# Hybrid transformer layer: adaptive modulation, latent attention, pooling, gates, output LayerNorm

A Trainium2 kernel in Tile, and a series of changes to it. Each change is traced through the code, then its result is given.

The kernel builds one Python list `J` of `Job` objects, and `execute` turns it into an unrolled order of events: DMA of weights into `raw` tiles, `convert` into an fp32r pair `hi`/`lo`, and the `fn` that issues the matmuls. The projection of the modulated input runs in four passes over the contraction chunks (`KGROUPS`), with partial sums parked in the `tok` tiles and, where `seeds` holds, copied back into PSUM banks by the seed jobs. `weave` mixes the jobs that compute the modulation, attention, pooling and gates in between. Features, partial results and late operands share tag `C`, short-lived tiles tag `W`, and weights the tags `raw`, `hi` and `lo`. Tile orders engines through the dependencies of these tiles and gives a tile a slot when it is first written, in code order within a tag.

## The inputs

The reference program's inputs, by name, type and shape:

~~~text
x: float32 [1, 256, 2048]
c: float32 [1, 2048]
positions: int32 [1, 256]
w_ada: float32 [1, 2048, 6144]
b_ada: float32 [1, 6144]
w_in: float32 [1, 2048, 9280]
b_gates: float32 [1, 4096]
q_norm_g: float32 [1, 512]
w_q_b: float32 [1, 512, 3072]
kv_norm_g: float32 [1, 512]
w_kv_b: float32 [1, 512, 4096]
w_mla_o: float32 [1, 2048, 2048]
w_pool_g: float32 [1, 4, 256, 256]
pool_scale: float32 [1, 1024]
w_pool_o: float32 [1, 1024, 2048]
w_out: float32 [1, 2048, 2048]
ln_g: float32 [1, 2048]
ln_b: float32 [1, 2048]
~~~

## The kernel

This version passes the check below. Parts that the changes do not touch are left out, as marked.

~~~python
import math
from contextlib import ExitStack
import concourse.bass as bass
import concourse.tile as tile
from concourse import mybir
from concourse.masks import make_identity
from concourse._compat import with_exitstack
F32 = mybir.dt.float32
F32R = mybir.dt.float32r
I32 = mybir.dt.int32
AF = mybir.ActivationFunctionType
ALU = mybir.AluOpType
P = 128
D = 2048
S = 256
KT = D // P
H = 16
DN = 128
DR = 64
DQ = DN + DR
DV = 128
RANK = 512
RK = RANK // P
POOL_WINDOWS = (2, 4, 8, 16)
PAD = 16
RMS_EPS = 1e-6
LN_EPS = 1e-5
ALPHA = 2.0 ** 0.25
UNIT = 2048
HALF = UNIT // 2
RAWB = 5
LEAD = {5: 2, 8: 2}
HB = 4
NCHUNK = 27
NW = 8
TAIL = 20
TAIL_STEPS = ((2, 0), (3, 1))
TC = 1536
SPIN = (54, 26, 8, 10, 8, 2, 2)
ROWS = (3, 7, 11, 15)
WQ = 6
WA = (0.05, 0.0, 0.0, 0.0)
WB = (0.85, 0.85, 0.85, 0.8)
N0, N1, P0, P1, M0, M1 = 0.13, 0.5, 0.35, 0.8, 0.84, 0.92
NEG = -3.0e38
ROPE = 0.04
NPO = (2, 2, 2, 2, 2, 2, 2, 0)
ORD = ((0, 0), (1, 1), (2, 2), (3, 3))
CB = 512
GA = ((0, 0.1, 0.7),)
GM = ((1, 0.05, 0.5), (2, 0.55, 0.9))
GO = ((3, 0.05, 0.7),)
OFF_QKV = 0
OFF_KPE = 1024
OFF_MG = 1088
OFF_PI = 3136
OFF_PG = 4160
OFF_G = 5184
def seeds(name, cb, k0):
    return k0 > 2 or k0 == 2 and cb % 2 == 1
KGROUPS = ((0, 2), (2, 3), (5, 5), (10, 6))
ADA = (((2, 3),), ((5, 3), (8, 2)), ((10, 2), (12, 4)))
@with_exitstack
def hybrid_layer(
    ctx: ExitStack,
# ... lines 66 to 69 left out
):
    nc = tc.nc
    V, A, T, G = nc.vector, nc.scalar, nc.tensor, nc.gpsimd
# ... lines 73 to 76 left out
    const = ctx.enter_context(tc.tile_pool(name="const", bufs=1))
    stage = ctx.enter_context(tc.tile_pool(name="stage", bufs=2))
    chunk = ctx.enter_context(tc.tile_pool(name="chunk", bufs=NCHUNK))
    work = ctx.enter_context(tc.tile_pool(name="work", bufs=2))
    psum = ctx.enter_context(tc.tile_pool(name="psum", bufs=4, space=bass.MemoryType.PSUM))
    psum2 = ctx.enter_context(tc.tile_pool(name="psum2", bufs=4, space=bass.MemoryType.PSUM))
    def bank():
        return psum.tile([P, 512], F32, tag="ps", name="ps")
    def sums():
        return psum2.tile([P, 512], F32, tag="ps2", name="ps2")
    def wk(n, name, dt=F32):
        return work.tile([P, 512], dt, tag="W", name=name, bufs=NW)[:, :n]
    def ck(dt=F32, shape=(P, 4, S), name="ck"):
        return chunk.tile(list(shape), dt, tag="C", name=name)
    def split(src, hi, lo):
        A.activation(hi, src, AF.Copy)
        V.tensor_tensor(lo, src, hi.bitcast(F32), op=ALU.subtract)
    def mm3(ps, wh, wl, xh, xl, first, last):
        T.matmul(ps, lhsT=wh, rhs=xh, start=first, stop=False, skip_group_check=True)
        T.matmul(ps, lhsT=wh, rhs=xl, start=False, stop=False, skip_group_check=True)
        T.matmul(ps, lhsT=wl, rhs=xh, start=False, stop=last, skip_group_check=True)
    def mm3t(ps, xh, xl, wh, wl, first, last):
        T.matmul(ps, lhsT=xh, rhs=wh, start=first, stop=False, skip_group_check=True)
        T.matmul(ps, lhsT=xl, rhs=wh, start=False, stop=False, skip_group_check=True)
        T.matmul(ps, lhsT=xh, rhs=wl, start=False, stop=last, skip_group_check=True)
    class Raw:
        def __init__(self, pieces, parts):
            self.pieces, self.left, self.tile = pieces, parts, None
        def fetch(self):
            self.tile = stage.tile([P, UNIT], F32, tag="raw", name="raw", bufs=RAWB)
            for dst, src in self.pieces(self.tile):
                nc.sync.dma_start(dst, src)
    class Job:
        def __init__(self, fn, raw=None, view=None, pool=None, stacked=False):
            self.fn, self.raw, self.view, self.pool, self.pair = fn, raw, view, pool, None
            self.stacked, self.barrier, self.lead = stacked, False, 0
        def convert(self):
            src = self.view(self.raw.tile)
            n = math.prod(src.shape[1:])
            if self.pool == "C":
                hi, lo = [ck(F32R, shape=(P, HALF), name=n) for n in ("wh", "wl")]
            else:
                hi, lo = [stage.tile([P, HALF], F32R, tag=n, name=n, bufs=HB) for n in ("hi", "lo")]
            if self.stacked:
                w = hi[:, :2 * n].rearrange("p (a h b) -> p a h b", a=src.shape[1], h=2)
                split(src, w[:, :, 0, :], w[:, :, 1, :])
                self.pair = (w.rearrange("p a h b -> p a (h b)"),)
            else:
                hi, lo = [w[:, :n].rearrange("p (a b) -> p a b", a=src.shape[1]) for w in (hi, lo)]
                split(src, hi, lo)
                self.pair = (hi, lo)
    def execute(jobs):
        events = []
        nxt, held = 0, 0
        for i, jb in enumerate(jobs):
            while nxt < len(jobs):
                j = jobs[nxt]
                if j.barrier and nxt > i:
                    break
                if j.view is None:
                    if j.raw is not None:
                        events.append((1, nxt))
                    nxt += 1
                    continue
                if j.pool is None:
                    if held >= HB:
                        break
                    held += 1
                events.append((0, nxt))
                nxt += 1
            if jb.raw is None or jb.view is not None:
                events.append((1, i))
            if jb.view is not None and jb.pool is None:
                held -= 1
        early = sorted(
            (n - (jobs[i].lead if kind else 0), n)
            for n, (kind, i) in enumerate(events)
        )
        order, seen = [], set()
        for _, n in early:
            r = jobs[events[n][1]].raw
            if r is not None and id(r) not in seen:
                seen.add(id(r))
                order.append(r)
        f, live = 0, 0
        for kind, i in events:
            jb = jobs[i]
            while f < len(order) and live < RAWB:
                order[f].fetch()
                f += 1
                live += 1
            if kind == 0:
                jb.convert()
            else:
                jb.fn(*(jb.pair or ((jb.raw.tile,) if jb.raw is not None and jb.view is None else ())))
                jb.pair = None
            if jb.raw is not None and (kind == 0 or jb.view is None):
                jb.raw.left -= 1
                if jb.raw.left == 0:
                    live -= 1
    def weave(main, *others):
        res = []
        n = len(main)
        marks = []
        for lst, a, b in others:
            for q, jb in enumerate(lst):
                marks.append((n * (a + (b - a) * (q + 1) / len(lst)), len(marks), jb))
        marks.sort(key=lambda m: m[:2])
        q = 0
        for i, jb in enumerate(main):
            res.append(jb)
            while q < len(marks) and marks[q][0] <= i + 1:
                res.append(marks[q][2])
                q += 1
        return res + [m[2] for m in marks[q:]]
    def todo(*fns):
        return [Job(f) for f in fns]
    def kview(src):
        return src.rearrange("(k p) n -> p k n", p=P)
    def block(src, nk, cols, fns, axis):
        n = nk * cols
        raw = Raw(lambda t: [(t[:, :n].rearrange("p (k n) -> p k n", k=nk), src)], len(fns))
        jobs = []
        for i, fn in enumerate(fns):
            def view(t, i=i):
                v = t[:, :n].rearrange("p (k n) -> p k n", k=nk)
                if axis == "c":
                    w = cols // len(fns)
                    return v[:, :, i * w:(i + 1) * w]
                w = nk // len(fns)
                return v[:, i * w:(i + 1) * w, :]
            jobs.append(Job(fn, raw, view))
        return jobs
    def tok_jobs(wv, col, k0, nk, stat, done, seeded=None, shared=None):
        banks = []
        def fn(wh, wl, k):
            if k == k0:
                banks.extend(seeded or (sums(), sums()))
            n = wh.shape[1]
            for t in range(2):
                for i in range(n):
                    xh, xl = stat(k + i)
                    ts = slice(t * P, (t + 1) * P)
                    mm3t(banks[t], xh[:, ts], xl[:, ts], wh[:, i, :], wl[:, i, :], seeded is None and k + i == k0, k + i == k0 + nk - 1)
            if k + n == k0 + nk:
                done(banks)
        if shared:
            raw, i = shared
            return [Job(
                lambda wh, wl: fn(wh, wl, k0), raw,
                lambda t: t.rearrange("p (k n) -> p k n", k=nk)[:, :, i * CB:(i + 1) * CB],
            )]
        jobs = []
        for ka in range(k0, k0 + nk, UNIT // CB):
            n = min(UNIT // CB, k0 + nk - ka)
            cuts = list(range(0, n, 2)) + [n]
            raw = Raw(
                lambda t, ka=ka, n=n: [
                    (t[:, :n * CB].rearrange("p (k n) -> p k n", k=n), wv[:, ka:ka + n, col:col + CB]),
                ], len(cuts) - 1,
            )
            for a, b in zip(cuts, cuts[1:]):
                def view(t, a=a, b=b):
                    return t[:, a * CB:b * CB].rearrange("p (k n) -> p k n", n=CB)
                jobs.append(Job(lambda wh, wl, k=ka + a: fn(wh, wl, k), raw, view))
        return jobs
    def turn(src, done):
        for b in range(2):
            pt = bank()
            for a in range(2):
                for t in range(2):
                    T.transpose(
                        pt[:, a * S + t * P:a * S + (t + 1) * P], src[:, t, (2 * b + a) * P:(2 * b + a + 1) * P], ident,
                    )
            done(b, pt.rearrange("p (a n) -> p a n", a=2))
    c_sb = const.tile([P, KT], F32, name="c_sb")
    nc.sync.dma_start(c_sb, c[0].rearrange("(p t) -> p t", t=KT))
    xt = []
    for t in range(2):
        for j in range(2):
            xx = ck(shape=(P, HALF), name="x0")
            nc.sync.dma_start(xx, x[t * P:(t + 1) * P, j * HALF:(j + 1) * HALF])
            xt.append(xx)
    s_c = const.tile([P, KT], F32, name="s_c")
    A.activation(s_c, c_sb, AF.Silu)
    ident = const.tile([P, P], F32, name="ident")
    make_identity(nc, ident)
    ones = const.tile([P, P], F32, name="ones")
    V.memset(ones, 1.0)
    ones_r = const.tile([P, P], F32R, name="ones_r")
    A.copy(ones_r, ones)
    vecs = const.tile([P, P], F32, name="vecs")
    V.memset(vecs, 0.0)
    vT = const.tile([P, 48], F32, name="vT")
    VB_ADA, VB_PS, VB_Q, VB_KV = 0, 32, 40, 44
    def load_vecs():
        for o, n, src in (
            (VB_ADA, 32, b_ada[0, 0:2 * D]), (VB_PS, 8, pool_scale[0]),
            (VB_Q, 4, q_norm_g[0]), (VB_KV, 4, kv_norm_g[0]),
        ):
            nc.scalar.dma_start(vecs[o:o + n, :], src.rearrange("(r q) -> r q", q=P))
    mask = const.tile([P, 3, P], F32, name="mask")
    rcount = const.tile([P, 4, PAD], F32, name="rcount")
    def late_consts():
        G.memset(mask, 0.0)
        for j in (0, 2):
            G.affine_select(
                out=mask[:, j, :], in_=mask[:, j, :], pattern=[[-1, P]], compare_op=ALU.is_ge,
                fill=NEG, base=0, channel_multiplier=1,
            )
        for g, w in enumerate(POOL_WINDOWS):
            G.memset(rcount[:, g, :], 1.0 / w)
            for t in range(min(w - 1, PAD)):
                G.memset(rcount[:, g, t:t + 1], 1.0 / (t + 1))
    w_ada_v = w_ada.rearrange("(p t) e -> p t e", t=KT)
    mod_shift = const.tile([P, KT], F32, name="mod_shift")
    mod_scale = const.tile([P, KT], F32, name="mod_scale")
    nT, hh, hl = [], [], []
    def accumulate(acc, src, t, first):
        if first:
            V.tensor_scalar(acc, src, s_c[:, t:t + 1], None, op0=ALU.mult)
        else:
            V.scalar_tensor_tensor(acc, src, s_c[:, t:t + 1], acc, op0=ALU.mult, op1=ALU.add)
    def accumulate_raw(acc, raw, per, ui):
        w = acc.shape[1]
        for i in range(per):
            accumulate(acc, raw[:, i * w:(i + 1) * w], ui * per + i, ui == i == 0)
    def modulation(pa, k0, nk):
        V.tensor_tensor(
            mod_shift[:, k0:k0 + nk], pa[:, 0:nk], vT[:, VB_ADA + k0:VB_ADA + k0 + nk], op=ALU.add,
        )
        V.scalar_tensor_tensor(
            mod_scale[:, k0:k0 + nk], pa[:, nk:2 * nk], 1.0,
            vT[:, VB_ADA + KT + k0:VB_ADA + KT + k0 + nk], op0=ALU.add, op1=ALU.add,
        )
    def fold(pa, acc, first, last):
        n = acc.shape[1] // P
        for j in range(n):
            T.matmul(
                pa[:, j:j + 1], lhsT=acc[:, j * P:(j + 1) * P], rhs=ones[:, 0:1], start=first and j == 0,
                stop=last, skip_group_check=True,
            )
    def ada_jobs(k0, nk):
        ncol = nk * P
        per = UNIT // (2 * ncol)
        nu = KT // per
        accs = []
        def unit(raw, ui):
            if ui == 0:
                accs.append((ck(shape=(P, 1024), name="acc") if nk > 2 else wk(512, "acc"))[:, :2 * ncol])
            accumulate_raw(accs[0], raw, per, ui)
        def pieces(t, ui):
            rv = t[:, :per * 2 * ncol].rearrange("p (t s n) -> p t s n", t=per, s=2)
            return [
                (rv[:, :, i, :], w_ada_v[:, ui * per:(ui + 1) * per, i * D + k0 * P:i * D + (k0 + nk) * P])
                for i in range(2)
            ]
        def finish():
            pa = bank()
            fold(pa, accs[0], True, True)
            modulation(pa, k0, nk)
            for k in range(k0, k0 + nk):
                h = nT[k // 4][:, k % 4, :]
                A.activation(h, h, AF.Identity, scale=mod_scale[:, k:k + 1], bias=mod_shift[:, k:k + 1])
            k = k0
            while k < k0 + nk:
                e = min(k0 + nk, (k // 4 + 1) * 4)
                if k // 4 == len(hh):
                    hh.append(ck(F32R, name="hh"))
                    hl.append(ck(F32R, name="hl"))
                sl = slice(k % 4, k % 4 + e - k)
                split(nT[k // 4][:, sl, :], hh[k // 4][:, sl, :], hl[k // 4][:, sl, :])
                k = e
        jobs = [Job(lambda r, ui=ui: unit(r, ui), Raw(lambda t, ui=ui: pieces(t, ui), 1)) for ui in range(nu)]
        for jb in jobs:
            jb.lead = LEAD.get(k0, 0)
        return jobs + todo(finish)
    def rstd_steps(dst, var, eps, ve, t):
        def a(between=lambda: None):
            V.tensor_scalar(ve, var, eps, None, op0=ALU.add)
            A.activation(t, ve, AF.Sqrt)
            between()
            V.reciprocal(dst, t)
        def b():
            if dst.shape[1] == 1:
                V.scalar_tensor_tensor(t, dst, dst, ve, op0=ALU.mult, op1=ALU.mult)
            else:
                V.tensor_tensor(t, dst, dst, op=ALU.mult)
                V.tensor_tensor(t, t, ve, op=ALU.mult)
            V.tensor_scalar(t, t, -0.5, 1.5, op0=ALU.mult, op1=ALU.add)
            V.tensor_tensor(dst, dst, t, op=ALU.mult)
        return a, b
    def ln_stats(stats):
        mv = work.tile([P, 8], F32, tag="mv", name="mv")
        V.bn_aggr(mv[:, 0:2], stats.rearrange("p a b -> p (a b)"))
        for f in rstd_steps(mv[:, 2:3], mv[:, 1:2], LN_EPS, mv[:, 3:4], mv[:, 4:5]):
            f()
        return mv[:, 0:1], mv[:, 2:3]
    def normalize(t, a, b, scale_bias, eng=A):
        rs, nmr = scale_bias
        xx = xt[2 * t + a // HALF][:, a % HALF:a % HALF + b - a]
        if eng is A:
            A.activation(xx, xx, AF.Identity, scale=rs, bias=nmr)
        else:
            V.tensor_scalar(xx, xx, rs, nmr, op0=ALU.mult, op1=ALU.add)
    def to_features(q):
        nT.append(ck(name="nT"))
        for t in range(2):
            pt = bank()
            for j in range(4):
                k = q * 4 + j
                T.transpose(
                    pt[:, j * P:(j + 1) * P], xt[2 * t + k // 8][:, (k % 8) * P:(k % 8 + 1) * P], ident,
                )
            A.copy(nT[q][:, :, t * P:(t + 1) * P], pt.rearrange("p (j n) -> p j n", j=4))
    def hsl(tiles, k):
        return tiles[k // 4][:, k % 4, :]
    tok = {n: [None] * c for n, c in (("qkv", 2), ("pi", 2), ("pg", 2), ("gp", 4), ("mg", 4), ("gm", 4))}
    OFFS = {"qkv": OFF_QKV, "pi": OFF_PI, "pg": OFF_PG, "gp": OFF_G + D, "mg": OFF_MG, "gm": OFF_G}
    w_in_v = kview(w_in)
    pi = []
    def win_tok_jobs(name, cb, k0, nk, first, last):
        seeded = [] if seeds(name, cb, k0) else None
        def seed():
            for t in range(2):
                seeded.append(sums())
                A.copy(seeded[t], tok[name][cb][:, t, :])
        def done(banks):
            if first:
                tok[name][cb] = ck(shape=(P, 2, CB), name=name)
            dst = tok[name][cb]
            for t in range(2):
# ... lines 409 to 415 left out
                elif name in ("mg", "pg"):
                    A.activation(d, banks[t], AF.Silu)
                else:
                    V.tensor_tensor(d, banks[t], biases[name, cb], op=ALU.add)
            if last and name in ("mg", "pg") and seeded is None:
# ... lines 421 to 426 left out
        def bias():
            b = wk(CB, "bias")
            o = (D if name == "gp" else 0) + cb * CB
            nc.gpsimd.dma_start(b, b_gates[0:1, o:o + CB].broadcast_to([P, CB]))
            biases[name, cb] = b
        shared = None
        if nk == 2:
            if cb % 2 == 0:
                c0 = OFFS[name] + cb * CB
                pair_raw[name] = Raw(lambda t: [
                    (t.rearrange("p (k n) -> p k n", k=2), w_in_v[:, k0:k0 + 2, c0:c0 + 2 * CB]),
                ], 2)
            shared = pair_raw[name], cb % 2
        jobs = tok_jobs(
            w_in_v, OFFS[name] + cb * CB, k0, nk, lambda k: (hsl(hh, k), hsl(hl, k)), done, seeded, shared,
        )
        if last and name in ("gp", "gm"):
            jobs[1:1] = todo(bias)
        return jobs, seed if seeded is not None else None
    def chain(blocks):
        res = []
        for jobs, seed in blocks:
            if seed:
                at = max(len(res) - 1, 0)
                res[at:at] = todo(seed)
            res += jobs
        return res
    biases, pair_raw = {}, {}
    def way_in():
        def w_load(cb):
            w = ck(shape=(P, 2, CB), name="w")
            c0 = OFFS["qkv"] + cb * CB
            nc.sync.dma_start(w, w_in_v[:, 0:2, c0:c0 + CB])
            return w
        def ada_load(i):
            r = ck(shape=(P, 2, 2, 2 * P), name="wa")
            for s in range(2):
                nc.sync.dma_start(r[:, :, s, :], w_ada_v[:, 2 * i:2 * i + 2, s * D:s * D + 2 * P])
            return r
        def direct(t, first):
            for j in range(4):
                T.matmul(
                    pa[:, j:j + 1], lhsT=r[t // 2][:, t % 2, j // 2, (j % 2) * P:(j % 2 + 1) * P], rhs=s_c[:, t:t + 1],
                    start=first and j == 0, stop=False, skip_group_check=True,
                )
        def collect(t):
            accumulate(acc, r[t // 2][:, t % 2].rearrange("p s n -> p (s n)"), t, t == own[0])
        def apply(k):
            h = wk(S, "h")
            a = A.activation(
                hsl(hh, k), hsl(nT, k), AF.Identity, scale=mod_scale[:, k:k + 1], bias=mod_shift[:, k:k + 1],
            )
            V.tensor_scalar(h, hsl(nT, k), mod_scale[:, k:k + 1], mod_shift[:, k:k + 1], op0=ALU.mult, op1=ALU.add)
            return a, V.tensor_tensor(hsl(hl, k), h, hsl(hh, k).bitcast(F32), op=ALU.subtract)
        def spin(n):
            b = bank()
            for _ in range(n):
                T.transpose(b[:, :P], ident, ident)
# ... lines 485 to 489 left out
        bn = [work.tile([P, 4, 6], F32, tag="bns", name="bns") for _ in range(2)]
# ... lines 491 to 493 left out
        def more(n):
            for _ in range(min(n, len(left))):
                collect(left.pop(0))
        def roots():
            m = work.tile([P, 7, 2], F32, tag="mv2", name="mv2", bufs=1)
# ... lines 499 to 524 left out
        w_hi, w_lo = zip(*[[stage.tile([P, HALF], F32R, tag=n, name=n, bufs=HB) for n in ("hi", "lo")] for _ in w])
# ... lines 526 to 536 left out
        def low(cb):
            V.tensor_tensor(w_lo[cb], w[cb].rearrange("p k n -> p (k n)"), w_hi[cb].bitcast(F32), op=ALU.subtract)
# ... lines 539 to 566 left out
    kpe = const.tile([P, 2, S], F32R, name="kpe")
    cos_t = const.tile([P, S], F32, name="cos_t")
    sin_t = const.tile([P, S], F32, name="sin_t")
    rc = const.tile([P, 2], F32, name="rc")
    rt = {}
    def rope_load():
        nc.sync.dma_start(rc, rope_const)
        rt["pos"] = wk(S, "pos", I32)
        nc.sync.dma_start(rt["pos"], positions[0:1, :].broadcast_to([P, S]))
    def parts3(v):
        res = []
        for _ in range(2):
            m, e = math.frexp(v)
            q = math.ldexp(math.floor(m * 2 ** 11), e - 11)
            res.append(q)
            v -= q
        res.append(v)
        return res
# ... lines 585 to 603 left out
    def rope(dst, ps, n):
        sw = wk(S, "sw")
        for b in range(n // 64):
            for o in (0, 32):
                A.copy(sw[b * 64 + o:b * 64 + o + 32, :], ps[b * 64 + 32 - o:b * 64 + 64 - o, :])
        V.tensor_tensor(sw[:n], sw[:n], sin_t[:n], op=ALU.mult)
        V.tensor_tensor(dst, ps[:n], cos_t[:n], op=ALU.mult)
        V.tensor_tensor(dst, dst, sw[:n], op=ALU.add)
# ... lines 612 to 632 left out
        def view(t, q):
            return t[:, q * n // 2:(q + 1) * n // 2].rearrange("p (k n) -> p k n", n=DR)
# ... lines 635 to 639 left out
    def norm_jobs():
        def sq(i):
            if i == 0:
                nm["r"] = work.tile([P, 4, 4], F32, tag="nr", name="nr", bufs=1)
            for t in range(2):
                junk = wk(CB, "sq")
                A.activation(junk, tok["qkv"][i][:, t, :], AF.Square, accum_out=nm["r"][:, 0, 2 * i + t:2 * i + t + 1])
        def rs(i):
            r = nm["r"]
            if i == 0:
                V.tensor_scalar(r[:, 0, :], r[:, 0, :], 1.0 / RANK, None, op0=ALU.mult)
            rstd_steps(r[:, 1, :], r[:, 0, :], RMS_EPS, r[:, 2, :], r[:, 3, :])[i]()
        def scale_(i):
            for t in range(2):
                q = tok["qkv"][i][:, t, :]
                A.activation(q, q, AF.Copy, scale=nm["r"][:, 1, 2 * i + t:2 * i + t + 1])
        def out(i):
            cn_h.append(ck(F32R, name="cn_h"))
            cn_l.append(ck(F32R, name="cn_l"))
            vb = (VB_Q, VB_KV)[i]
            turn(tok["qkv"][i], scaled(cn_h[i], cn_l[i], vb))
# ... lines 661 to 664 left out
    def scaled(h, l, vb):
        def done(b, ps):
            for a in range(2):
                f = 2 * b + a
                sc = vT[:, vb + f:vb + f + 1]
                A.activation(h[:, f, :], ps[:, a, :], AF.Copy, scale=sc)
                V.scalar_tensor_tensor(
                    l[:, f, :], ps[:, a, :], sc, h[:, f, :].bitcast(F32), op0=ALU.mult, op1=ALU.subtract,
                )
        return done
    def pi_turn(i):
        pi.append(ck(name="pi"))
        turn(tok["pi"][i], lambda b, ps: A.copy(pi[i][:, 2 * b:2 * b + 2, :], ps))
# ... lines 678 to 680 left out
        def window(g, i):
            ug = pi[g // 2][:, 2 * (g % 2):2 * (g % 2) + 2, :]
            src = pst["src"] if i else ug
            sh = 1 << i
            nx = wk(512, "win").rearrange("p (a n) -> p a n", a=2)
            V.tensor_tensor(nx[:, :, sh:], src[:, :, sh:], src[:, :, :S - sh], op=ALU.add)
            V.tensor_copy(nx[:, :, :sh], src[:, :, :sh])
            pst["src"] = nx
# ... lines 689 to 701 left out
        def parts():
            pl_h.append(ck(F32R, name="pl_h"))
            pl_l.append(ck(F32R, name="pl_l"))
            split(pst["pl"], pl_h[-1], pl_l[-1])
# ... lines 706 to 730 left out
    def zp_turn(i):
        zp_h.append(ck(F32R, name="zp_h"))
        zp_l.append(ck(F32R, name="zp_l"))
        turn(tok["pg"][i], scaled(zp_h[i], zp_l[i], VB_PS + 4 * i))
    w_pool_o_v, w_mla_o_v, w_out_v = kview(w_pool_o), kview(w_mla_o), kview(w_out)
    def pool_out(cb):
        def done(banks):
            dst = tok["gp"][cb]
            for t in range(2):
                V.tensor_tensor(dst[:, t, :], banks[t], dst[:, t, :], op=ALU.mult)
        return tok_jobs(
            w_pool_o_v, cb * CB, 0, 8, lambda k: (zp_h[k // 4][:, k % 4, :], zp_l[k // 4][:, k % 4, :]), done,
        )
# ... lines 744 to 748 left out
        def feats(wh, wl, i, name):
            ps = sums()
            for a in range(2):
                for k in range(RK):
                    o = 2 * k + a
                    mm3(ps[:, a * S:(a + 1) * S], wh[:, o, :], wl[:, o, :], cn_h[i][:, k, :], cn_l[i][:, k, :],
                        k == 0, k == RK - 1)
            cur[name] = ck(F32R, shape=(P, 2, 2, S), name=name)
            split(ps.rearrange("p (a n) -> p a n", a=2), cur[name][:, 0], cur[name][:, 1])
# ... lines 758 to 797 left out
                def view(t, n=n, w=w, c0=cuts[i], c1=cuts[i + 1]):
                    return t[:, :n].rearrange("p (g d) -> p g d", d=w)[:, :, c0:c1]
# ... lines 800 to 805 left out
    def scores(i):
# ... lines 807 to 810 left out
        for n, (x_, y_) in enumerate(((0, 0), (0, 1), (1, 0))):
            T.matmul(p1, lhsT=qn[:, x_, a, P:], rhs=kn[:, y_, a, :], start=n == 0, stop=False, skip_group_check=True)
        for y_ in range(2):
            T.matmul(p1, lhsT=qp[:, P:], rhs=kpe[:, y_, :], start=False, stop=y_ == 1, skip_group_check=True)
        for x_ in range(2):
            T.matmul(p0, lhsT=qn[:, x_, a, :P], rhs=kn[:, :, a, :P], start=x_ == 0, stop=False, skip_group_check=True)
        T.matmul(p0, lhsT=qp[:, :P], rhs=kpe[:, :, :P], start=False, stop=True, skip_group_check=True)
        sb = wk(3 * P, "sb")
        st = work.tile([P, 4], F32, tag="st", name="st", bufs=4)
        V.tensor_tensor(sb[:, :P], p0[:, 1, :], m2[:, :P], op=ALU.add)
        for t, sl in tiles:
            V.tensor_tensor_reduce(
                out=sb[:, sl], in0=p1 if t else p0[:, 0, :], in1=m2[:, sl] if t else sb[:, sl],
                scale=-scale, scalar=3.0e38, op0=ALU.add, op1=ALU.min, accum_out=st[:, t:t + 1],
            )
# ... lines 826 to 829 left out
    def transp(i):
        sb, st = probs[i]
        V.reciprocal(st[:, 2:4], st[:, 2:4])
        pt = bank()
        for j in range(3):
            T.transpose(pt[:, j * P:(j + 1) * P], sb[:, j * P:(j + 1) * P], ident)
        pT = wk(3 * P, "pT")
        A.copy(pT, pt[:, :3 * P])
        probs[i] = pT, st
# ... lines 839 to 854 left out
    def z_turn(i):
        if i % 4 != 3:
            return
        qt = i // 4
        z_h.append(ck(F32R, name="zh"))
        z_l.append(ck(F32R, name="zl"))
        def done(b, ps):
            sl = slice(2 * b, 2 * b + 2)
            split(ps, z_h[qt][:, sl, :], z_l[qt][:, sl, :])
        turn(tok["mg"][qt], done)
    g1 = []
    def gate_jobs(cb):
        accs = []
        def unit(raw, ui):
            if ui == 0:
                accs.extend((wk(512, "acc"), wk(512, "brow")[0:1]))
                nc.sync.dma_start(accs[1], b_ada[0:1, 2 * D + cb * 512:2 * D + (cb + 1) * 512])
            accumulate_raw(accs[0], raw, 4, ui)
        def parts():
            V.tensor_tensor(accs[0][0:1], accs[0][0:1], accs[1], op=ALU.add)
            src = accs[0]
            accs[:] = [wk(512, name, F32R) for name in ("acch", "accl")]
            split(src, *accs)
        def finish():
            if cb % 2 == 0:
                g1.append(ck(shape=(P, 2, 512), name="g1"))
            ps = bank()
            T.matmul(ps, lhsT=ones_r, rhs=accs[0], start=True, stop=False)
            T.matmul(ps, lhsT=ones_r, rhs=accs[1], start=False, stop=True)
            A.activation(g1[cb // 2][:, cb % 2, :], ps, AF.Identity, bias=ones[:, 0:1])
        cs = slice(2 * D + cb * 512, 2 * D + (cb + 1) * 512)
        return [
            Job(
                lambda r, ui=ui: unit(r, ui),
                Raw(lambda t, ui=ui: [
                    (t.rearrange("p (t n) -> p t n", t=4), w_ada_v[:, ui * 4:(ui + 1) * 4, cs]),
                ], 1),
            ) for ui in range(4)
        ] + todo(parts, finish)
    mh, ml = [], []
    def mla_out(cb):
        def done(banks):
            m = tok["gm"][cb]
            for t in range(2):
                V.tensor_tensor(m[:, t, :], banks[t], m[:, t, :], op=ALU.mult)
                V.tensor_tensor(m[:, t, :], m[:, t, :], tok["gp"][cb][:, t, :], op=ALU.add)
        return tok_jobs(
            w_mla_o_v, cb * CB, 0, KT, lambda k: (z_h[k // 4][:, k % 4, :], z_l[k // 4][:, k % 4, :]), done,
        )
    def m_turn(cb):
        mh.append(ck(F32R, name="mh"))
        ml.append(ck(F32R, name="ml"))
        def done(b, ps):
            sl = slice(2 * b, 2 * b + 2)
            split(ps, mh[cb][:, sl, :], ml[cb][:, sl, :])
        turn(tok["gm"][cb], done)
    fin = {}
    nrow = const.tile([P, 6], F32R, name="nrow")
    V.tensor_scalar(nrow, ones[:, 0:6], 0.0, None, op0=ALU.mult)
    for i in (1, 5):
        V.tensor_copy(nrow[:, i:i + 1], ones[:, 0:1])
    pick = const.tile([6, 2], F32, name="pick")
    V.tensor_tensor(pick[:, 0:1], ident[:6, 4:5], ident[:6, 5:6], op=ALU.add)
    V.tensor_scalar(pick[:, 1:2], pick[:, 0:1], -2.0, 1.0, op0=ALU.mult, op1=ALU.add)
    def final_loads():
        fin["u"] = [[ck(shape=(P, 2, 512), name="ua") for _ in range(2)] for _ in range(2)]
        fin["g"] = [ck(shape=(P, 2, 512), name="lg") for _ in range(2)]
        fin["b"] = [ck(shape=(P, 2, 512), name="lb") for _ in range(2)]
        fin["s"] = [work.tile([P, 4 + t, 6], F32, tag=f"fs{t}", name=f"fs{t}", bufs=1) for t in range(2)]
        for j in range(2):
            cs = slice(j * 1024, (j + 1) * 1024)
            for t in range(2):
                nc.sync.dma_start(fin["u"][t][j].rearrange("p a n -> p (a n)"), x[t * P:(t + 1) * P, cs])
            nc.sync.dma_start(fin["g"][j].rearrange("p a n -> p (a n)"), ln_g[0:1, cs].broadcast_to([P, 1024]))
            nc.sync.dma_start(fin["b"][j].rearrange("p a n -> p (a n)"), ln_b[0:1, cs].broadcast_to([P, 1024]))
    def residual(t, cb, ps, c0=0, c1=512, si=None):
        n = c1 - c0
        tmp = wk(n, "tmp")
        V.tensor_tensor(tmp, ps[:, :n], g1[cb // 2][:, cb % 2, c0:c1], op=ALU.mult)
        uc = fin["u"][t][cb // 2][:, cb % 2, c0:c1]
        V.scalar_tensor_tensor(uc, uc, ALPHA, tmp, op0=ALU.mult, op1=ALU.add)
        V.bn_stats(fin["s"][t][:, cb if si is None else si, :], uc)
    def part(name, t, j, c0=0, c1=512):
        w = fin[name][t][j // 2] if name == "u" else fin[name][j // 2]
        return w[:, j % 2, c0:c1]
    def centre(t, j, mu, c0=0, c1=512):
        u = part("u", t, j, c0, c1)
        V.scalar_tensor_tensor(u, u, mu, part("g", t, j, c0, c1), op0=ALU.subtract, op1=ALU.mult)
    def put(t, j, c0=0, c1=512, eng=nc.sync):
        eng.dma_start(out[t * P:(t + 1) * P, j * 512 + c0:j * 512 + c1], part("u", t, j, c0, c1))
    def close(t, j, rs, c0=0, c1=512):
        u = part("u", t, j, c0, c1)
        V.scalar_tensor_tensor(u, u, rs, part("b", t, j, c0, c1), op0=ALU.mult, op1=ALU.add)
        put(t, j, c0, c1)
    def closing_norm_0():
        mu, rs = ln_stats(fin["s"][0])
        for j in range(4):
            centre(0, j, mu)
        for j in range(4):
            close(0, j, rs)
    def rows_load():
        fin["r"] = stage.tile([P, UNIT], F32, tag="raw", name="rows", bufs=RAWB)[:6, :TC]
        for i in range(6):
            nc.sync.dma_start(fin["r"][i:i + 1], (ln_g, ln_b)[i % 2][0:1, :TC])
    def rows_split():
        rh, fin["rw"] = [
            stage.tile([P, UNIT], F32R, tag="raw", name=n, bufs=RAWB)[:6, :TC] for n in ("rowh", "roww")
        ]
        A.activation(rh, fin["r"], AF.Copy)
        G.tensor_scalar(rh.bitcast(F32), rh.bitcast(F32), pick[:, 1:2], None, op0=ALU.mult)
        G.tensor_scalar(fin["r"], fin["r"], pick[:, 0:1], None, op0=ALU.mult)
        G.tensor_tensor(fin["rw"], fin["r"], rh.bitcast(F32), op=ALU.add)
        v = ck(F32R, shape=(P, 2, 512), name="v")
        fin["v"] = v[:, 0, :], v[:, 1, :]
        split(part("u", 1, 0), *fin["v"])
    def closing_norm_1():
        mv = work.tile([P, 8], F32, tag="mv", name="mv")
        mu, ve, rs, t, nmr = mv[:, 0:1], mv[:, 3:4], mv[:, 2:3], mv[:, 4:5], mv[:, 5:6]
        banks = [bank() for _ in range(4)]
        dg, st = wk(2 * P, "dg", F32R), wk(P, "st", F32R)[:6]
        for _ in range(TAIL):
            T.transpose(banks[3][:, :P], ident, ident)
        V.bn_aggr(mv[:, 0:2], fin["s"][1].rearrange("p a b -> p (a b)"))
        a, b = rstd_steps(rs, mv[:, 1:2], LN_EPS, ve, t)
        a()
        b()
        A.activation(dg[:, :P], ident, AF.Copy, scale=rs)
        V.tensor_scalar(nmr, mu, rs, -1.0, op0=ALU.mult, op1=ALU.mult)
        A.copy(nrow[:, 0:1], nmr)
        A.copy(nrow[:, 4:5], nmr)
        V.scalar_tensor_tensor(dg[:, P:], ident, rs, dg[:, :P].bitcast(F32), op0=ALU.mult, op1=ALU.subtract)
        V.tensor_tensor(nrow[:, 2:3], nmr, nrow[:, 0:1].bitcast(F32), op=ALU.subtract)
        def outer(j):
            cs = slice(j * 512, (j + 1) * 512)
            T.matmul(banks[j], lhsT=st, rhs=fin["rw"][:, cs], start=j > 0, stop=True, skip_group_check=True)
        for i, (d, v) in enumerate(((0, 0), (0, 1), (1, 0))):
            T.matmul(
                banks[0], lhsT=dg[:, d * P:(d + 1) * P], rhs=fin["v"][v], start=i == 0, stop=False,
                skip_group_check=True,
            )
            if i == 1:
                T.transpose(banks[3][:6, :P], nrow.bitcast(F32), ident)
        A.copy(st, banks[3][:6, :P])
        outer(2)
        outer(1)
        outer(0)
        centre(1, 3, mu)
        close(1, 3, rs)
        for j, c0, c1 in ((2, 0, 512), (1, 0, 384), (1, 384, 512)):
            u = part("u", 1, j, c0, c1)
            V.scalar_tensor_tensor(u, u, rs, banks[j][:, c0:c1], op0=ALU.mult, op1=ALU.add)
            put(1, j, c0, c1)
        A.copy(part("u", 1, 0), banks[0])
        put(1, 0, eng=nc.scalar)
    def out_mm(ps, t, kc, k0, wh, wl, first, last):
        for k in range(2):
            xh = mh[kc][:, k0 + k, t * P:(t + 1) * P]
            xl = ml[kc][:, k0 + k, t * P:(t + 1) * P]
            T.matmul(ps, lhsT=xh, rhs=wh[:, k, :], start=first and k == 0, stop=False)
            T.matmul(ps, lhsT=xh, rhs=wl[:, k, :], start=False, stop=False)
            T.matmul(ps, lhsT=xl, rhs=wh[:, k, :], start=False, stop=last and k == 1)
    def out_jobs(cb):
        banks = {}
        keep = []
        def fn(wh, wl, kc, kh):
# ... lines 1020 to 1027 left out
            if cb < 3:
                out_mm(banks[1], 1, kc, 2 * kh, wh, wl, first, last)
            else:
                keep.append((kc, kh, wh, wl, first, last))
            if last:
                if cb < 3:
# ... lines 1034 to 1036 left out
                    V.tensor_tensor(u, u, part("g", 1, cb), op=ALU.mult)
                else:
                    with tc.manual_schedule(engines={getattr(mybir.EngineType, e) for e in ("PE", "DVE", "Activation")}):
                        residual(0, cb, banks[0])
# ... lines 1041 to 1047 left out
                        closing_norm_1()
        jobs = []
        for kc in range(4):
            jobs += block(
                w_out_v[:, kc * 4:(kc + 1) * 4, cb * 512:(cb + 1) * 512], 4, 512,
                [lambda a, b, q=q, kc=kc: fn(a, b, kc, q) for q in range(2)], "k",
            )
        if cb == 3:
            for jb in jobs[:4]:
                jb.pool = "C"
        return jobs
    J = []
    with tc.manual_schedule(engines={getattr(mybir.EngineType, e) for e in ("PE", "DVE", "Activation", "SP")}):
        behind = way_in()
    J += todo(late_consts)
    for gi, g in enumerate(KGROUPS):
        main = chain([
            win_tok_jobs(n, cb, *g, gi == 0, gi == 3)
            for n in tok for cb in range(len(tok[n])) if gi or n != "qkv"
        ])
        if gi == 0:
            main[4:4] = todo(lambda: after.close())
        if gi == 1:
            main[1:1] = todo(rope_load)
        if gi < 3:
            J += weave(main, ([j for a in ADA[gi] for j in ada_jobs(*a)], WA[gi], WB[gi]))
        else:
            J += weave(main, (todo(rope_tables), 0.0, ROPE), (norm_jobs(), N0, N1), (kpe_jobs(), 0.55, 0.56), (pool_jobs(), P0, P1), (mix_jobs(), M0, M1))
    po = [j for cb in range(4) for j in pool_out(cb)]
    mo = [mla_out(cb) for cb in range(4)]
# ... lines 1078 to 1081 left out
    for p in range(H // 2):
        npo = NPO[p]
        if p < H // 2 - 1:
            fill = weave(latent_jobs(p + 1, pairs[p + 1]), (po[:npo], 0.0, 1.0))
            po = po[npo:]
        else:
            fill = po + mo[0][:6]
            mo[0] = mo[0][6:]
        steps = []
        for i in range(2 * p, 2 * p + 2 if p < H // 2 - 1 else H + last):
            for f, d in stages:
                if 0 <= i - d < H:
                    steps.append(Job(lambda f=f, i=i - d: f(i)))
        att += weave(fill, (steps, 0.0, 1.0))
    def gates(lst):
        res = []
        for cb, a, b in lst:
            gj = gate_jobs(cb)
            res += [(gj[:-1], a, b - 0.02), (gj[-1:], b, b + 0.01)]
        return res
    J += weave(att, *gates(GA))
    for cb in range(1, 4):
        mo[cb][2:2] = todo(lambda cb=cb: m_turn(cb - 1))
    J += weave([j for m in mo for j in m], *gates(GM))
    oj = [out_jobs(cb) for cb in range(4)]
    oj[0][2:2] = todo(lambda: m_turn(3))
    J += weave([j for m in oj for j in m], (todo(final_loads), 0.0, 0.1), *gates(GO))
    after = ExitStack()
    for i in behind:
        after.enter_context(tc.issue_after(i.ins))
    execute(J)
_INS = ['x', 'c', 'positions', 'w_ada', 'b_ada', 'w_in', 'b_gates', 'q_norm_g', 'w_q_b', 'kv_norm_g', 'w_kv_b',
        'w_mla_o', 'w_pool_g', 'pool_scale', 'w_pool_o', 'w_out', 'ln_g', 'ln_b']
_OUTS = [((1, 256, 2048), 'float32')]
def _rope_const():
    import numpy as np
    f = (10000.0 ** (-np.arange(0, DR, 2, dtype=np.float64) / DR)).astype(np.float32)
    inv = np.tile(f, 4)
    sign = np.tile(np.repeat(np.array([-1.0, 1.0], np.float32), 32), 2)
    return np.ascontiguousarray(np.stack([inv, sign], axis=1))
def kernel(**inputs):
# ... lines 1123 to 1130 left out
    for name, a in feeds:
        arrays[f"in_{name}_dram"] = a
        args.append(nc.dram_tensor(f"in_{name}_dram", a.shape, _mybir.dt.from_np(a.dtype), kind="ExternalInput").ap())
    for i, (shape, dtype) in enumerate(_OUTS):
        dt = _mybir.dt.from_np(_np.dtype(dtype))
        args.append(nc.dram_tensor(f"out_{i}_dram", shape, dt, kind="ExternalOutput").ap())
# ... lines 1137 to 1141 left out
~~~

## The check

Each version is built for the chip and then run in the instruction-level simulator with its race detector on. The run must end, and the outputs must be finite and agree with the reference within bounds. A version can fail by a data race (a PSUM bank conflict among them), a semaphore race, a deadlock, NaN or inf, wrong values, a read of memory that it has not written, or a refusal by the build. The simulator fills memory that was never written with NaN and refuses most reads of bytes that still belong to an earlier tile. Tile gives a tile its slot at its first write; tiles of one tag take their slots in the order in which the code first writes them, while other ready work may be reordered; a deadlock over slots is found when the kernel is built.

## Change 1, to the kernel above

~~~diff
--- before.py
+++ after.py
@@ -148,13 +148,9 @@
                 events.append((1, i))
             if jb.view is not None and jb.pool is None:
                 held -= 1
-        early = sorted(
-            (n - (jobs[i].lead if kind else 0), n)
-            for n, (kind, i) in enumerate(events)
-        )
         order, seen = [], set()
-        for _, n in early:
-            r = jobs[events[n][1]].raw
+        for kind, i in events:
+            r = jobs[i].raw
             if r is not None and id(r) not in seen:
                 seen.add(id(r))
                 order.append(r)
@@ -347,10 +343,9 @@
                 sl = slice(k % 4, k % 4 + e - k)
                 split(nT[k // 4][:, sl, :], hh[k // 4][:, sl, :], hl[k // 4][:, sl, :])
                 k = e
-        jobs = [Job(lambda r, ui=ui: unit(r, ui), Raw(lambda t, ui=ui: pieces(t, ui), 1)) for ui in range(nu)]
-        for jb in jobs:
-            jb.lead = LEAD.get(k0, 0)
-        return jobs + todo(finish)
+        return [
+            Job(lambda r, ui=ui: unit(r, ui), Raw(lambda t, ui=ui: pieces(t, ui), 1)) for ui in range(nu)
+        ] + todo(finish)
     def rstd_steps(dst, var, eps, ve, t):
         def a(between=lambda: None):
             V.tensor_scalar(ve, var, eps, None, op0=ALU.add)
~~~

The change drops the sort by `lead` in `execute`, so raw tiles are fetched in event order, and `ada_jobs` no longer sets `lead` on its jobs. Two things are to be checked: whether every `Raw` is fetched before the `convert` or `fn` that reads its `raw.tile`, and whether the slots of tag `raw`, reused in the new order, are always freed by earlier events within `RAWB`.

In the version it starts from, only `ada_jobs(5, 3)` and `ada_jobs(8, 2)` had a nonzero `lead`, so only their 8 + 4 raw tiles can move relative to the others. The new loop appends a `Raw` to `order` at its first event. For a job with a `view` that is its convert, appended to `events` before its `(1, i)`; an ada job has only `(1, nxt)`. The `while` with `order[f].fetch()` runs before `jb.convert()` or `jb.fn`. A tile could be missing there only if five tiles ahead of it were all started and unfinished.

Both kinds of consuming event are appended as `nxt` rises, so raw tiles are consumed in job order. In group `(2, 3)`, `tok_jobs` cuts 3 chunks at 0, 2 and 3: two jobs per tile, with no other weight tile of `main` between them. An ada tile has one part and reaches `left == 0` inside its own event. So at most two started and unfinished tiles stand ahead of any event, against `RAWB` of 5. `live` drops only at `left == 0`, so a reused slot belongs to a tile whose readers are all written earlier.

Verdict: it passes the check.

Result: the version passed the check.

## Change 2, on top of change 1

~~~diff
--- before.py
+++ after.py
@@ -28,11 +28,10 @@
 ALPHA = 2.0 ** 0.25
 UNIT = 2048
 HALF = UNIT // 2
-RAWB = 5
-LEAD = {5: 2, 8: 2}
+RAWB = 6
 HB = 4
-NCHUNK = 27
-NW = 8
+NCHUNK = 26
+NW = 7
 TAIL = 20
 TAIL_STEPS = ((2, 0), (3, 1))
 TC = 1536
@@ -109,7 +108,7 @@
     class Job:
         def __init__(self, fn, raw=None, view=None, pool=None, stacked=False):
             self.fn, self.raw, self.view, self.pool, self.pair = fn, raw, view, pool, None
-            self.stacked, self.barrier, self.lead = stacked, False, 0
+            self.stacked, self.barrier = stacked, False
         def convert(self):
             src = self.view(self.raw.tile)
             n = math.prod(src.shape[1:])
~~~

The change raises `RAWB` to 6, lowers `NCHUNK` to 26 and `NW` to 7, and deletes `LEAD` and the `lead` attribute. Two things are to be checked: whether seven slots of tag `W` cover the tiles live together in attention and the gate jobs, and whether `v` in `rows_split` gets one of 26 `C` slots without waiting on a reader that comes after it.

`gate_jobs` takes `acc` and `brow`, then `acch` and `accl`: four `W` tiles. It and attention join `J` after all of `KGROUPS`, and `rows_split` with `v` comes later still. Slots of a tag go out in code order, so an earlier `C` tile decides.

That tile is written in `finish` of `ada_jobs(12, 4)`, marked at 0.85 of the 72 jobs of group `(5, 5)`, ahead of group `(10, 6)`. Live there are the 18 `tok` tiles, which group `(10, 6)` must still read and complete, `hh` and `hl` 0 to 2 (six), and `nT[3]`. `acc` ended with `fold`. That is 25, and `hh[3]` makes 26.

`split` then needs `hl[3]`, the 27th. Its subtract itself reads `nT[3]` and `hh[3]`. The `tok` tiles wait for chunks 12 to 15, which read `hl[3]`. The older `hh` and `hl` wait for `kpe_jobs()`, woven at 0.55 of that last group, since the 64 columns at `OFF_KPE` are projected from all 16 chunks, and its converts need `hi` slots, all four of which (`HB` = 4) the first two blocks' jobs for chunks 12 to 15 keep. Every holder waits for `hl[3]`, and `hl[3]` waits for a holder.

Verdict: it deadlocks.

Result: the version deadlocked.

~~~text
DeadlockException: Deadlock detected!
Tile hl_2507 (needed by I-2509, InstTensorTensor from kernel.py::92) is waiting for a slot of tag 'C' of pool 'chunk' (bufs=26); all of that tag's slots are held by gm_825, gm_851, gm_892, gm_913, gp_634, gp_659, gp_682, gp_708, h_369, h_370, hh_1525, hh_2506, hh_874, hl_1526, hl_875, mg_736, mg_757, mg_780, mg_801, nT_384, pg_585, pg_606, pi_531, pi_557, qkv_415, qkv_430.
Tile ps2_2763 (needed by I-2764, InstTensorCopy from kernel.py::397) is waiting for a slot of tag 'ps2' (without tag= or offset=, a tile's tag is its name) of pool 'psum2' (bufs=4); all of that tag's slots are held by ps2_2644, ps2_2646, ps2_2684, ps2_2686.
[cut]
~~~

## Change 3, on top of change 1

This one passes the check and is taken as given; later changes start from it.

~~~diff
--- before.py
+++ after.py
@@ -29,7 +29,6 @@
 UNIT = 2048
 HALF = UNIT // 2
 RAWB = 5
-LEAD = {5: 2, 8: 2}
 HB = 4
 NCHUNK = 27
 NW = 8
@@ -109,7 +108,7 @@
     class Job:
         def __init__(self, fn, raw=None, view=None, pool=None, stacked=False):
             self.fn, self.raw, self.view, self.pool, self.pair = fn, raw, view, pool, None
-            self.stacked, self.barrier, self.lead = stacked, False, 0
+            self.stacked, self.barrier = stacked, False
         def convert(self):
             src = self.view(self.raw.tile)
             n = math.prod(src.shape[1:])
~~~

## Change 4, on top of change 3

~~~diff
--- before.py
+++ after.py
@@ -28,8 +28,8 @@
 ALPHA = 2.0 ** 0.25
 UNIT = 2048
 HALF = UNIT // 2
-RAWB = 5
-HB = 4
+RAWB = 6
+HB = 3
 NCHUNK = 27
 NW = 8
 TAIL = 20
@@ -958,8 +958,8 @@
         G.tensor_scalar(rh.bitcast(F32), rh.bitcast(F32), pick[:, 1:2], None, op0=ALU.mult)
         G.tensor_scalar(fin["r"], fin["r"], pick[:, 0:1], None, op0=ALU.mult)
         G.tensor_tensor(fin["rw"], fin["r"], rh.bitcast(F32), op=ALU.add)
-        v = ck(F32R, shape=(P, 2, 512), name="v")
-        fin["v"] = v[:, 0, :], v[:, 1, :]
+        v = stage.tile([P, UNIT], F32R, tag="raw", name="v", bufs=RAWB)
+        fin["v"] = v[:, :512], v[:, 512:1024]
         split(part("u", 1, 0), *fin["v"])
     def closing_norm_1():
         mv = work.tile([P, 8], F32, tag="mv", name="mv")
~~~

The change sets `RAWB` to 6 and `HB` to 3, and moves `v` in `rows_split` from tag `C` to tag `raw`. Two things are to be checked: whether `v` gets a `raw` slot while `fin["r"]`, `rh` and `fin["rw"]` hold theirs, and whether three `hi`/`lo` slots suffice for the pairs that `keep` holds in `out_jobs(3)` until their last matmul.

`fin["r"]`, `rh` and `fin["rw"]` take three `raw` slots and `v` a fourth. The weight tiles of `out_jobs(3)`, one per `kc`, share the tag, and each loses its last reader with its second `convert`. With the tile of `kc` 3 still unconverted the count is 5 of 6, so `v` has its slot.

`out_jobs(3)` has eight jobs. `jobs[:4]` use pool `"C"`, so the pairs of `kc` 2 and 3 take four `hi` tiles. For `cb` 3 `fn` does `keep.append((kc, kh, wh, wl, first, last))` in place of the matmuls into `banks[1]`. The eighth pair is appended in the call where `last` is true, so the kept matmuls belong to that call's `manual_schedule` block. `execute` does `held -= 1` right after it appends the `fn` event of such a job, blind to `keep`.

The eighth `convert` is therefore written while jobs five, six and seven keep 3 of `HB` = 3 slots. Those are freed by the kept matmuls, in a block that opens with `residual(0, cb, banks[0])`. In PE's fixed order there, kept matmuls that read the eighth pair come before the last readers of the other three pairs, and the eighth pair's `hi` waits for one of those slots.

Verdict: it deadlocks.

Result: the version deadlocked.

~~~text
DeadlockException: Deadlock detected!
Tile hi_7159 (needed by I-7161, InstActivation from kernel.py::91) is waiting for a slot of tag 'hi' (without tag= or offset=, a tile's tag is its name) of pool 'stage' (bufs=3); all of that tag's slots are held by hi_7067, hi_7088, hi_7117.
If the tiles on a line above must be live at the same time, raise bufs= for their tag or give some of them another tag.
  line 1131, in kernel: with _tile.TileContext(nc, schedule_with_timeline_sim=True) as tc:
~~~

## Change 5, on top of change 3

~~~diff
--- before.py
+++ after.py
@@ -30,7 +30,7 @@
 HALF = UNIT // 2
 RAWB = 5
 HB = 4
-NCHUNK = 27
+NCHUNK = 26
 NW = 8
 TAIL = 20
 TAIL_STEPS = ((2, 0), (3, 1))
~~~

The change lowers `NCHUNK` from 27 to 26, leaving one slot fewer for tiles of tag `C`. Two things are to be checked: whether `v` in `rows_split` gets a slot beside `mh`, `ml`, `g1`, the `final_loads` tiles and the kept `wh`/`wl` without waiting on a later reader, and whether the `tok`, `nT`, `hh`, `hl` and `acc` tiles live together during `KGROUPS` fit 26 slots.

At `rows_split`, `mh` and `ml` hold 8 slots, `g1[1]` 1, the `final_loads` tiles 8 and the kept `wh`/`wl` 8. `g1[0]` was last read by `residual` for `cb` 1. `v` is the 26th tile and waits for no later reader.

From the end of group `(0, 2)` until group `(10, 6)` completes them, the 18 `tok` tiles stay live. When `ada_jobs(12, 4)` writes `acc`, `hh` and `hl` 0 to 2 add six, `nT[3]` one and `acc` one: 26. In `finish`, `fold` ends `acc`, `hh[3]` takes its slot, and `hl[3]` is the 27th.

Its writer, `V.tensor_tensor(lo, src, hi.bitcast(F32), op=ALU.subtract)`, itself reads `nT[3]` and `hh[3]`. In group `(10, 6)` each block's jobs for chunks 12 to 15 read `hl[3]`. Two blocks stop there with four `hi` tiles (`HB` = 4) and four `sums()` banks of four, so no `tok` tile is completed. `kpe_jobs()`, the later reader of the older `hh` and `hl` for the columns at `OFF_KPE`, needs `hi` slots behind them. No `C` slot comes back, and the build deadlocks.

Verdict: it deadlocks.

Result: the version deadlocked.

~~~text
DeadlockException: Deadlock detected!
Tile hl_2505 (needed by I-2507, InstTensorTensor from kernel.py::92) is waiting for a slot of tag 'C' of pool 'chunk' (bufs=26); all of that tag's slots are held by gm_822, gm_849, gm_890, gm_911, gp_632, gp_657, gp_680, gp_705, h_369, h_370, hh_1523, hh_2504, hh_872, hl_1524, hl_873, mg_733, mg_754, mg_778, mg_799, nT_384, pg_582, pg_603, pi_529, pi_554, qkv_415, qkv_430.
Tile ps2_2761 (needed by I-2762, InstTensorCopy from kernel.py::397) is waiting for a slot of tag 'ps2' (without tag= or offset=, a tile's tag is its name) of pool 'psum2' (bufs=4); all of that tag's slots are held by ps2_2642, ps2_2644, ps2_2682, ps2_2684.
[cut]
~~~
